# A change to a kernel

A Trainium2 kernel in raw Bass. Each change is traced through the code before it is run; then its result is given, and at the end why.

## The inputs

From the reference program:

~~~python
D_MODEL = 2048
BATCH = 1
SEQ = 256
DEPTH = 4
N_MIXERS = 4
N_SSD = (DEPTH + 3) // 4
N_FOX = (DEPTH + 2) // 4
N_MLA = (DEPTH + 1) // 4
N_S5 = DEPTH // 4
ALPHA = (2.0 * DEPTH) ** 0.25
BETA = (8.0 * DEPTH) ** -0.25
LN_EPS = 1e-5
RMS_EPS = 1e-6
Q_BLOCK = 128
SSD_EXPAND = 2
SSD_D_INNER = SSD_EXPAND * D_MODEL
SSD_HEADDIM = 64
SSD_HEADS = SSD_D_INNER // SSD_HEADDIM
SSD_GROUPS = 8
SSD_STATE = 128
SSD_CONV = 4
SSD_CHUNK = 128
SSD_CONV_DIM = SSD_D_INNER + 2 * SSD_GROUPS * SSD_STATE
SSD_IN_DIM = SSD_D_INNER + SSD_CONV_DIM + SSD_HEADS
DT_PROJ_SCALE = 0.1
FOX_HEADS = 16
FOX_HEAD_DIM = D_MODEL // FOX_HEADS
FOX_WIDTH = FOX_HEADS * FOX_HEAD_DIM
FOX_IN_DIM = 4 * FOX_WIDTH + FOX_HEADS
FGATE_PROJ_SCALE = 0.1
MLA_HEADS = 16
MLA_Q_RANK = 512
MLA_KV_RANK = 512
MLA_NOPE = 128
MLA_ROPE = 64
MLA_V = 128
MLA_WIDTH = MLA_HEADS * MLA_V
MLA_IN_DIM = MLA_Q_RANK + MLA_KV_RANK + MLA_ROPE + MLA_WIDTH
ROPE_BASE = 10000.0
S5_WIDTH = D_MODEL
S5_GROUP = 16
def setup_inputs(seed=0):
    out = dict(first_inputs(seed))
    for name, value in second_inputs(seed + 1).items():
        if name != "x":
            out[name + "_2"] = value
    return out
def setup_inputs(seed=0):
    import zlib
    import numpy as np
    out = dict(_drawn_inputs(seed))
    spreads = {}
    factors = {'ssd_conv_b': 5.59,
     'ssd_norm_w': 8.0,
     'mla_q_norm': 8.0,
     'mla_kv_norm': 8.0,
     's5_lambda_re': 64.0,
     's5_lambda_im': 64.0,
     's5_log_step': 64.0,
     's5_b_re': 64.0,
     's5_b_im': 64.0,
     's5_c_re': 64.0,
     's5_c_im': 64.0,
     's5_d': 6.666,
     's5_w_glu': 2.892,
     's5_b_glu': 8.0,
     'g_mix_2': 3.149,
     'diff_lambda_2': 4.531,
     'diff_subln_2': 5.566,
     'g_cross_2': 8.0,
     'g_mem_2': 8.0,
     'g_ffn_2': 4.094,
     'conv_b_2': 28.654,
     'g_final_2': 7.703}
    for name, (base, spread) in spreads.items():
        noise = np.random.default_rng([zlib.crc32(name.encode()), seed]).standard_normal(out[name].shape)
        drawn = base * np.exp(spread * noise) if base else spread * noise
        out[name] = jnp.asarray(drawn.astype(out[name].dtype))
    for name, factor in factors.items():
        out[name] = (out[name] * factor).astype(out[name].dtype)
    return out
~~~

## The kernel

This version passes the check below. Parts that the changes do not touch are left out, as marked.

~~~python
from contextlib import ExitStack
import numpy as np
import concourse.bass as bass
from concourse import mybir
F32 = mybir.dt.float32
F32R = mybir.dt.float32r
I32 = mybir.dt.int32
ACT = mybir.ActivationFunctionType
ALU = mybir.AluOpType
AX = mybir.AxisListType
P = 128
T = 256
TT = T // P
D = 2048
# ... lines 15 to 19 left out
LEAD = 3
# ... lines 21 to 29 left out
CHUNKS5 = 16
FOX_SLOT = SSD_GROUPS * 16 + 1
MLA_SLOT = FOX_SLOT + 4 * 20 + 1
S5_SLOT = MLA_SLOT + 9 + 4 * 12
CKV_SLOT = S5_SLOT + 64
MIX_SLOT = CKV_SLOT + 8
# ... lines 36 to 40 left out
    at = [0]
# ... lines 42 to 154 left out
C_ID, C_TRI, C_TRIQ, C_ONES = 0, 128, 256, 384
# ... lines 156 to 160 left out
CONSTS = C_NHALF + 64
# ... lines 162 to 187 left out
def arrays(w):
# ... lines 189 to 192 left out
    con, hot, add = shape_constants()
# ... lines 194 to 225 left out
class At:
    def __init__(self, first, step=0, it=None):
        self.first, self.step, self.it = first, step, it
    def plus(self, k):
        return At(self.first + k, self.step, self.it)
    def over(self, k):
        assert self.step % k == 0
        return At(self.first // k, self.step // k, self.it)
    def times(self, k):
        return At(self.first * k, self.step * k, self.it)
    def value(self):
        return self.first if self.it is None else self.it * self.step + self.first
def wait(engine, sem, at, k=0):
    at = at.plus(k) if isinstance(at, At) else At(at + k)
    if at.it is not None:
        assert at.step + at.first > 0
        engine.wait_ge(sem, at.value())
    elif at.first > 0:
        engine.wait_ge(sem, at.first)
class Claims:
# ... lines 246 to 253 left out
    def claim(self, pair):
        if self.it is None:
            self.used[pair] += 1
            return At(self.used[pair] - 1)
        self.local[pair] += 1
        return At(self.used[pair] - self.start * self.step[pair] + self.local[pair] - 1, self.step[pair], self.it)
# ... lines 260 to 262 left out
def program(nc, a, keep):
    def sb(name, shape, dt=F32, within=keep):
        return within.enter_context(nc.sbuf_tensor(name, shape, dt))
    def sem(name):
        return keep.enter_context(nc.semaphore(name))
    acc = sb("acc", [P, TT, D])
    XH = sb("XH", [P, KC, T], F32R)
    XL = sb("XL", [P, KC, T], F32R)
    with ExitStack() as loads:
        raw = sb("raw", [P, RING, SLOT], F32, loads)
    WL = sb("WL", [P, RING, SLOT], F32R)
# ... lines 274 to 276 left out
    con = sb("con", [P, CONSTS])
# ... lines 278 to 294 left out
    ident = con[:, C_ID:C_ID + P]
    tri = con[:, C_TRI:C_TRI + P]
    triq = con[:, C_TRIQ:C_TRIQ + P]
# ... lines 298 to 330 left out
    with ExitStack() as s:
# ... lines 332 to 371 left out
        with ExitStack() as s2:
            toep = sb("toep", [P, 16, 384], within=s2)
            with ExitStack() as s3:
                rows2 = sb("rows2", [P, D], within=s3)
# ... lines 376 to 381 left out
            cprob = toep_row[:, 0:D].rearrange("p (h q k) -> p h q k", h=MEM_HEADS, q=TT)
            cprobT = toep_row[:, D:2 * D].rearrange("p (h n) -> p h n", h=MEM_HEADS)
# ... lines 384 to 391 left out
    with ExitStack() as s:
# ... lines 393 to 403 left out
        d5 = sb("d5", [P, CHUNKS5], within=s)
# ... lines 405 to 412 left out
        rows5 = con[:, C_TRI:C_MASK].rearrange("p (k j r i) -> p k j r i", k=2, j=4, r=3)
# ... lines 414 to 422 left out
    bank = [banks[:, i, :] for i in range(8)]
# ... lines 424 to 427 left out
    direct_dram = nc.dram_tensor("direct_scratch", [CHUNKS5, P, P], F32, kind="Internal").ap()
# ... lines 429 to 431 left out
    hi_ready = sem("hi_ready")
    lo_ready = sem("lo_ready")
    slots_used = sem("slots_used")
# ... lines 435 to 441 stand in the diff
    xh_ready = sem("xh_ready")
    xl_ready = sem("xl_ready")
# ... lines 444 to 470 left out
    x_silu = sem("x_silu")
    back_done = sem("back_done")
# ... lines 473 to 479 stand in the diff
    decay_ready = sem("decay_ready")
    m_ready = sem("m_ready")
# ... lines 482 to 524 left out
    direct_ready = sem("direct_ready")
    direct_stored = sem("direct_stored")
    rows_ready = sem("rows_ready")
    turns_stored = sem("turns_stored")
    turns_loaded = [sem(f"turns_loaded{i}") for i in range(2)]
    trig_ready = sem("trig_ready")
# ... lines 531 to 537 stand in the diff
    y5h_ready = sem("y5h_ready")
# ... lines 539 to 545 stand in the diff
    gnat_ready = sem("gnat_ready")
    unat2_ready = sem("unat2_ready")
    gT_done = sem("gT_done")
# ... lines 549 to 578 left out
    def slot_width(n):
# ... lines 580 to 582 left out
        r = n.first + n.step - MIX_SLOT
        if not 0 <= r < CROSS_SLOT - MIX_SLOT:
            return SLOT
        return 4 * 384 if r < 8 or (r - 8) % 12 < 8 else 2 * N
    EARLY = {x + LEAD for x in (FOX_SLOT, MLA_SLOT, S5_SLOT, MIX_SLOT, CROSS_SLOT, FFN_SLOT)}
    def split_high(act, n, early=False):
        if n.it is None and (n.first >= SLOTS or (n.first in EARLY and not early)):
            return
        wait(act, raw_loaded[n.first % RING], n.over(RING).times(16), 16)
        wait(act, slots_used, n, 1 - PARTS)
        at = slice(0, slot_width(n))
        nc.scalar.activation(WH[:, n.first % PARTS, at], raw[:, n.first % RING, at], ACT.Copy).then_inc(hi_ready, 1)
    def split_low(dve, n, early=False):
        if n.it is None and (n.first >= SLOTS or (n.first in EARLY and not early)):
            return
        wait(dve, hi_ready, n, 1)
        at = slice(0, slot_width(n))
        nc.vector.tensor_tensor(WL[:, n.first % RING, at], raw[:, n.first % RING, at],
                                WH[:, n.first % PARTS, at].bitcast(F32), ALU.subtract).then_inc(lo_ready, 1)
    def first_lows(pool, slot, r):
        pool.wait_ge(src_ready, 4 * (r - 1) + 2)
        for n in range(slot, slot + (1 if slot == S5_SLOT else 2)):
            low_in_halves(pool, n)
    def low_in_halves(pool, n):
# ... lines 607 to 609 left out
        for lo in (0, half):
            at = slice(lo, lo + half)
# ... lines 612 to 614 left out
    def products(pe, n, chunks, width, pair, first, last, xh=XH, xl=XL, k0=0, cols=None, done=True, only=None,
                 tts=range(TT)):
        wait(pe, lo_ready, n, 1)
        place, low = n.first % PARTS, n.first % RING
        wh = WH[:, place, 0:chunks * width].rearrange("p (k n) -> p k n", k=chunks)
        wl = WL[:, low, 0:chunks * width].rearrange("p (k n) -> p k n", k=chunks)
        lo, hi = cols or (0, width)
        for k in only or range(chunks):
            for tt in tts:
                out = pairs[pair][tt][:, lo:hi]
                at = slice(tt * P, tt * P + P)
                start, stop = first and k == 0, last and k == chunks - 1
                nc.tensor.matmul(out, xh[:, k0 + k, at], wh[:, k, lo:hi], start=start, stop=False)
                nc.tensor.matmul(out, xh[:, k0 + k, at], wl[:, k, lo:hi], start=False, stop=False)
                ins = nc.tensor.matmul(out, xl[:, k0 + k, at], wh[:, k, lo:hi], start=False, stop=stop)
        if done:
            ins.then_inc(slots_used, 1)
        return ins
    def products_across(pe, n, pair, s, ks=range(4)):
# ... lines 634 to 637 left out
        for k in ks:
            for c in range(4):
                out = banks[:, 2 * pair + c // 2, (c % 2) * T:(c % 2) * T + T]
                at = slice(c * P, c * P + P)
# ... lines 642 to 645 left out
        if ks[-1] == 3:
            ins.then_inc(slots_used, 1)
    def out_products_of(pe, claims, n, c, pair, chunks=4, first=0):
        wait(pe, free[pair], claims.claim(pair))
        products(pe, n.plus(c), chunks, N, pair, True, True, YH, YL, k0=first)
    def begin_half(pe, claims, slot, chunks, begun, c, upto):
        if begun[c] == 0 and c % 2 == 0:
            wait(pe, free[c // 2], claims.claim(c // 2))
        half_products(pe, At(slot + c), chunks, bank[c][:, :], 0, range(begun[c], upto))
        begun[c] = upto
    def last_products(pe, claims, slot, i, source, chunks=4, begun=(0, 0, 0, 0), turn_second=None, beside=None):
        for tt in range(TT):
            for c in range(4):
# ... lines 659 to 664 left out
                if c % 2 == 0 and (tt or not begun[c]):
                    wait(pe, free[c // 2], claims.claim(c // 2))
                rest = range(0 if tt else begun[c], chunks)
                half_products(pe, At(slot + c), chunks, bank[c][:, :], tt, rest).then_inc(slots_used if tt else half_done, 1)
                if tt == 1 and c == 2 and i is not None:
                    turn_groups(pe, i, source, 0, 2)
        if i is not None:
            turn_groups(pe, i, source, 2, 4)
    def half_products(pe, n, chunks, out, tt, ks):
# ... lines 674 to 677 left out
        at = slice(tt * P, tt * P + P)
# ... lines 679 to 683 left out
    def first_products(pe, claims, n, width, pair, i, source, ends=True):
        wait(pe, free[pair], claims.claim(pair))
        for s in range(2):
            pe.wait_ge(xl_ready, 8 * i + s + 1)
            products(pe, n.plus(s), 4, width, pair, s == 0, False, k0=4 * s, tts=(0,), done=False)
        turn_groups(pe, i, source, 4, 6)
        for s in range(2):
            pe.wait_ge(xl_ready, 8 * i + 4 + s + 1)
            products(pe, n.plus(s), 4, width, pair, s == 0, False, k0=4 * s, tts=(1,))
            turn_groups(pe, i, source, 6 + s, 7 + s)
        pe.wait_ge(xl_ready, 8 * i + 7)
        products(pe, n.plus(2), 4, width, pair, False, False, k0=8)
# ... lines 696 to 701 stand in the diff
            dve.wait_ge(half_done, half_count[0])
        else:
            dve.wait_ge(slots_used, slot + c + 1)
        at = acc[:, tt, c * N:c * N + N]
        ins = nc.vector.tensor_tensor(at, at, bank[c][:, :], ALU.add)
        if c % 2:
            ins.then_inc(free[c // 2], 1)
# ... lines 709 to 711 left out
    def add_out(dve, n, c, pair):
        wait(dve, slots_used, n, c + 1)
        for tt in range(TT):
            at = acc[:, tt, c * N:c * N + N]
            ins = nc.vector.tensor_tensor(at, at, pairs[pair][tt][:, :], ALU.add)
        ins.then_inc(free[pair], 1)
    def evacuate(act, dst, pair, n, width=N):
        wait(act, slots_used, n, 1)
        for tt in range(TT):
            ins = nc.scalar.activation(dst[:, tt, 0:width], pairs[pair][tt][:, 0:width], ACT.Copy)
        ins.then_inc(free[pair], 1)
# ... lines 723 to 727 left out
    def narrow_products(pe, n, out):
# ... lines 729 to 736 left out
        ins.then_inc(slots_used, 1)
    def keep_busy(pe, out, count):
        for _ in range(count):
            nc.tensor.transpose(out, ident, ident)
    def turn_groups(pe, i, source, lo, hi):
# ... lines 742 to 749 stand in the diff
            for k in range(4):
                ins = nc.tensor.transpose(bank[4 + q % 4][:, k * P:k * P + P],
                                          rows_of(source, tt, slice((c + k) * P, (c + k + 1) * P)), ident)
            ins.then_inc(xt_done, 1)
    def turn_high(act, i, lo=0, hi=8):
        for q in range(lo, hi):
            tt, c = q // 4, 4 * (q % 4)
            if i == 5:
                act.wait_ge(slots_used, CKV_SLOT + 2 * (q % 4) + 2)
            act.wait_ge(xt_done, 8 * i + q + 1)
            nc.scalar.activation(XH[:, c:c + 4, tt * P:tt * P + P],
                                 bank[4 + q % 4][:, :].rearrange("p (k t) -> p k t", k=4), ACT.Copy).then_inc(xh_ready, 1)
    def turn_low(dve, i, lo=0, hi=8):
        for q in range(lo, hi):
            tt, c = q // 4, 4 * (q % 4)
            dve.wait_ge(xh_ready, 8 * i + q + 1)
            at = (slice(None), slice(c, c + 4), slice(tt * P, tt * P + P))
            nc.vector.tensor_tensor(XL[at], bank[4 + q % 4][:, :].rearrange("p (k t) -> p k t", k=4),
                                    XH[at].bitcast(F32), ALU.subtract).then_inc(xl_ready, 1)
    def scale_residual(dve):
        for tt in range(TT):
            nc.vector.tensor_scalar(acc[:, tt, :], acc[:, tt, :], ALPHA, None, ALU.mult)
        dve.drain()
    turn_after = {0: 0, 1: 0, 2: 1, 3: 2, 4: 3, 5: 5, 6: 6, 7: 7}
    HALVES = [(tt, slice(h * D // 2, (h + 1) * D // 2)) for tt in range(TT) for h in range(2)]
    def statistics(dve, source, c):
        dve.drain()
        for tt in range(TT):
            nc.vector.bn_stats(stats[:, tt, c, :], source[:, tt, c * N:c * N + N])
    def last_out(dve, slot, i, norm, begun=False, low_second=None, beside=None):
# ... lines 780 to 790 left out
        if i is not None:
            turn_low(dve, i, 0, 2)
        add_half(dve, slot, 1, 3)
        norm(dve, 1)
        if i is not None:
            turn_low(dve, i, 2, 6)
            dve.wait_ge(lo_ready, slot + 3 + LEAD)
            split_low(dve, At(slot + 3 + LEAD))
            turn_low(dve, i, 6, 7)
            split_low(dve, At(slot + 4 + LEAD), True)
            turn_low(dve, i, 7, 8)
    def last_splits(act, slot, i, begun=False):
# ... lines 803 to 805 left out
        if i is not None:
            turn_high(act, i, 0, 2)
        split_high(act, At(slot + 2 + LEAD))
        if i is not None:
            turn_high(act, i, 2, 4)
        split_high(act, At(slot + 3 + LEAD))
        if i is not None:
            turn_high(act, i, 4, 6)
            split_high(act, At(slot + 4 + LEAD), True)
            turn_high(act, i, 6, 8)
    def aggregate(dve, tt, of=stats):
# ... lines 817 to 837 left out
        def norm(dve, tt, of=stats):
# ... lines 839 to 856 left out
        for tt in range(TT):
# ... lines 858 to 873 left out
    def ssd_tensor(pe, claims):
# ... lines 875 to 888 left out
        def turn_half(g, tt):
            wait(pe, normed, g, 1 + tt)
            for k in range(4):
                ins = nc.tensor.transpose(bank[6 + k // 2][:, (k % 2) * T + tt * P:(k % 2) * T + tt * P + P],
                                          yn[:, tt, k * P:k * P + P], ident)
# ... lines 894 to 903 left out
        def group(g, n, first, last):
            wait(pe, free[1], claims.claim(1))
            for s in range(4):
                products(pe, n.plus(s), 4, N, 1, s == 0, s == 3, k0=4 * s)
# ... lines 908 to 911 left out
            wait(pe, free[0], claims.claim(0))
            products(pe, n.plus(4), 4, N, 0, True, False)
# ... lines 914 to 919 left out
            for k in range(6):
                for tt in range(TT):
                    source = natx[:, tt, k * P:k * P + P] if k < 4 else natbc[:, tt, (k - 4) * P:(k - 3) * P]
                    ins = nc.tensor.transpose(bank[4 + k // 2][:, (k % 2) * T + tt * P:(k % 2) * T + tt * P + P],
                                              source, ident)
            ins.then_inc(turned, 1)
            for s in range(1, 4):
                products(pe, n.plus(4 + s), 4, N, 0, False, s == 3, k0=4 * s)
            wait(pe, x_silu, g, 1)
            for tt in range(TT):
                for k in range(4):
                    nc.tensor.transpose(bank[4 + tt][:, k * P:k * P + P], xc[:, k, tt * P:tt * P + P], ident)
            nc.tensor.transpose(bank[6][:, 0:P], xc[:, 4, 0:P], ident).then_inc(back_done, 1)
# ... lines 933 to 937 left out
            if first:
                wait(pe, free[1], claims.claim(1))
            for c in range(3):
                if first:
                    products(pe, o.plus(c), 4, 256, 1, c == 0, False, k0=4 * c)
# ... lines 943 to 947 left out
            if first:
                products(pe, o.plus(3), 4, 256, 1, False, True, k0=12)
# ... lines 950 to 955 left out
            nc.tensor.matmul(bank[4][:, :], xc[:, 5, P:T], state[:, :], start=True, stop=True).then_inc(yoff_done, 1)
            if not first and not last:
# ... lines 958 to 964 stand in the diff
            group(At(i), At(1 + 16 * i), False, False)
        group(At(SSD_GROUPS - 1), At(1 + 16 * (SSD_GROUPS - 1)), False, True)
        pe.wait_ge(yl_ready, SSD_GROUPS)
        last_products(pe, claims, FOX_SLOT - 4, 1, acc, turn_second=lambda: turn_half(At(SSD_GROUPS - 1), 1))
# ... lines 969 to 1076 left out
    def ssd_vector(dve):
        dve.wait_ge(params_loaded, 16 * 5)
        nc.vector.tensor_scalar(hrow[:, :], hrow[:, :], 0.5, None, ALU.mult)
        def time_steps(n):
            wait(dve, slots_used, n, 1)
# ... lines 1082 to 1176 left out
        def weighted(g, k):
            c, half = k // 2, k % 2
            wait(dve, decay_ready, g.times(4), k + 1)
            nc.vector.tensor_tensor(em[:, c, 4 * half:4 * half + 4, :], decay[:, k % 2, :, :],
                                    cbm[:, c:c + 1, :].to_broadcast([P, 4, P]), ALU.mult).then_inc(m_ready, 1)
        def group(g, n, first, last):
            if g.it is None:
                xs = slice(4 * g.first, 4 * g.first + 4)
                bc = slice(32 + g.first, 48, 8)
# ... lines 1186 to 1236 left out
            dve.drain()
            nc.vector.tensor_tensor(by_head(xdte[:, :]), by_head(xdt[:, 0, :]), wide(heads(ea[:, 0, :], g)),
# ... lines 1239 to 1245 stand in the diff
            o = n.plus(8)
            if first:
# ... lines 1248 to 1332 left out
        for tt in range(TT):
# ... lines 1334 to 1349 left out
        for j, at in enumerate((0, K_AT[kind])):
# ... lines 1351 to 1389 left out
        for tt in range(TT):
            ins = nc.tensor.transpose(bank[7][:, T + tt * P:T + tt * P + P], yh[:, tt, :], ident)
        ins.then_inc(headT_done, 1)
    def head_to_sbuf(act, m, p, pair, n, kind):
        wait(act, slots_used, n, 1)
        wait(act, head_ready, m, -1)
        for tt in range(TT):
            ins = nc.scalar.activation(nat[:, p, tt, 0:WIDTH[kind]], pairs[pair][tt][:, 0:WIDTH[kind]], ACT.Copy)
        ins.then_inc(free[pair], 1)
# ... lines 1399 to 1476 left out
        for tt in range(TT):
# ... lines 1478 to 1495 left out
        for tt in range(TT):
# ... lines 1497 to 1503 left out
    def fox_tensor(pe, claims):
# ... lines 1505 to 1514 left out
        def body(m, n, first):
            o = 0
            for h in range(4):
# ... lines 1518 to 1521 left out
                else:
                    wait(pe, free[pair], claims.claim(pair))
# ... lines 1524 to 1550 left out
    def last_heads_tensor(pe, claims, m, kind, slot, i, source, chunks=4, begun=None):
# ... lines 1552 to 1620 left out
    def fox_vector(dve):
        def forget_gates(n):
            dve.wait_ge(params_loaded, 16 * 6)
            wait(dve, slots_used, n, 1)
# ... lines 1625 to 1687 left out
    def mla_tensor(pe, claims):
        first_products(pe, claims, At(MLA_SLOT), N, 0, 2, acc)
        wait(pe, free[1], claims.claim(1))
# ... lines 1691 to 1694 left out
        wait(pe, free[1], claims.claim(1))
        products(pe, At(z), 4, N, 1, True, False)
        pe.wait_ge(kpe_rows, 1)
        for tt in range(TT):
# ... lines 1699 to 1712 left out
        for tt in range(TT):
# ... lines 1714 to 1718 left out
        def up_queries(n, pair):
            wait(pe, free[pair], claims.claim(pair))
# ... lines 1721 to 1741 left out
        def body(m, n):
# ... lines 1743 to 1747 left out
            wait(pe, free[1], claims.claim(1))
# ... lines 1749 to 1888 left out
    def mla_vector(dve):
# ... lines 1890 to 1896 left out
        for tt in range(TT):
# ... lines 1898 to 1915 left out
        dve.wait_ge(slots_used, MLA_SLOT + 9)
# ... lines 1917 to 2041 left out
    def s5_tensor(pe, claims):
        def across(i, ks=range(4)):
            pair, s = BLOCK5[i]
            if s == 0 and ks[0] == 0:
                wait(pe, free[pair], claims.claim(pair))
            if i >= 32 and ks[0] == 0:
                pe.wait_ge(y5l_ready, s + 1)
            products_across(pe, At(S5_SLOT + i), pair, s, ks)
        def turn_inputs(c):
# ... lines 2051 to 2053 left out
            for x in range(2):
                for j in range(4):
                    ins = nc.tensor.transpose(bank[4 + 2 * x][:, j * P:j * P + P],
                                              bs5[:, x, j, :, :].rearrange("p s i -> p (s i)"), ident)
# ... lines 2058 to 2068 left out
        def direct_of(c):
            pe.wait_ge(csel_ready, c + 1)
            pe.wait_ge(wb_ready, c + 1)
            for x in range(2):
                for j in range(4):
                    ins = nc.tensor.matmul(bank[4][32 * j:32 * j + 32, 0:P], bs5[:, x, j, 0, :],
                                           cs5[:, x, j, 0:4, :].rearrange("p n i -> p (n i)"),
                                           start=x == 0, stop=x == 1)
            ins.then_inc(direct_done, 1)
        def outputs_of(c):
            pe.wait_ge(state_made, c + 1)
            pe.wait_ge(direct_ready, 16 * 4 * (c + 1))
# ... lines 2081 to 2089 left out
        pe.wait_ge(xl_ready, 25)
        keep_busy(pe, bank[4][:, 0:P], 60)
        turn_groups(pe, 3, acc, 4, 6)
        for i in range(4):
            pe.wait_ge(xl_ready, 28 + i + 1)
            across(i)
            if i < 2:
                turn_groups(pe, 3, acc, 6 + i, 7 + i)
        turn_inputs(0)
# ... lines 2099 to 2107 stand in the diff
            outputs_of(c)
            across(i + 1, (2,))
            if c + 1 < CHUNKS5:
# ... lines 2111 to 2114 left out
        def outs(j, i, swap=0):
            pe.wait_ge(o5l_ready, j + 1)
            for c in range(4):
                out_products_of(pe, claims, At(S5_SLOT + i), c, (c + swap) % 2)
        def gate(j, i, pair):
            wait(pe, free[pair], claims.claim(pair))
            for s in range(4):
                products_across(pe, At(S5_SLOT + i + s), pair, s)
# ... lines 2123 to 2129 left out
        for c in range(4):
            out_products_of(pe, claims, At(S5_SLOT + 56), c, c % 2)
            if c == 1:
                pe.wait_ge(rvec_ready, 1)
                turn_groups(pe, 4, memory, 0, 4)
        turn_groups(pe, 4, memory, 4, 8)
# ... lines 2136 to 2138 left out
    def s5_scalar(act):
        n = S5_SLOT
# ... lines 2141 to 2149 left out
        def ring(c):
            nc.scalar.activation(ring5[:, :, 1:64], co5[:, R4, 4 * c:4 * c + 4].unsqueeze(2).to_broadcast([P, 4, 63]),
# ... lines 2152 to 2165 left out
        def rows_of_chunk(c):
            four = slice(4 * c, 4 * c + 4)
# ... lines 2168 to 2185 left out
        def highs(q):
            nc.scalar.activation(XH[:, 4 * q:4 * q + 4, :], uy5[:, 4 * q:4 * q + 4, :], ACT.Copy).then_inc(y5h_ready, 1)
        def keep_z(b):
            act.wait_ge(slots_used, n + 16 + 4 * b + 4)
            pair = b % 2
            nc.scalar.activation(z5[:, 4 * b:4 * b + 4, :].rearrange("p c t -> p (c t)"),
                                 banks[:, 2 * pair:2 * pair + 2, :].rearrange("p b n -> p (b n)"),
                                 ACT.Copy).then_inc(free[pair], 1)
# ... lines 2194 to 2201 left out
        act.wait_ge(slots_used, n + 4)
        stack(0, (0, 1), range(16))
        act.drain().then_inc(u4_ready, 1)
# ... lines 2205 to 2214 stand in the diff
                trig(c + 1)
                ring(c + 1)
            if c == 0:
                stack(0, (2, 3), range(16))
            if c == 1:
                stack(0, (3, 4), range(16)).then_inc(free[0], 1)
            b = c // 2
            if 2 <= c < 8:
                if c % 2 == 0:
                    act.wait_ge(slots_used, n + 4 * b + 4)
                    stack(b, (0, 4), range(8))
                else:
                    stack(b, (0, 4), range(8, 16)).then_inc(free[b % 2], 1)
# ... lines 2228 to 2232 left out
            if c + 1 < CHUNKS5:
# ... lines 2234 to 2243 left out
        highs(3)
# ... lines 2245 to 2249 left out
        def glu(j, pair, last):
            nc.scalar.activation(tz5[:, :, :], z5[:, 4 * j:4 * j + 4, :], ACT.Tanh, scale=0.5).then_inc(ztanh_ready, 1)
            act.wait_ge(slots_used, n + last + 1)
# ... lines 2253 to 2255 left out
            ins.then_inc(free[pair], 1)
            act.drain().then_inc(gtanh5_ready, 1)
        def high_gated(j, last):
            act.wait_ge(o5_ready, j + 1)
            if last:
                act.wait_ge(slots_used, n + last)
# ... lines 2262 to 2279 left out
        turn_high(act, 4, 0, 4)
# ... lines 2281 to 2283 left out
        turn_high(act, 4, 4, 8)
        split_to(66)
    def s5_vector(dve):
        n = S5_SLOT
# ... lines 2288 to 2292 left out
        def select(target, kind, powers, t1, t2, c):
            four = slice(4 * c, 4 * c + 4)
            shape = [P, 4, powers, 32]
            re, im = (pows5[:, x, 0:powers, kind, four].rearrange("p n j -> p j n").unsqueeze(3).to_broadcast(shape)
                      for x in range(2))
            lo, hi = (rows5[:, kind, :, r:r + 2, :].rearrange("p j r i -> p j (r i)").unsqueeze(2).to_broadcast(shape)
# ... lines 2299 to 2304 left out
            for h in range(2):
                at = slice(64 * h, 64 * h + 64)
# ... lines 2307 to 2320 left out
        def scan(c):
            dve.wait_ge(v_done, c + 1)
            dve.wait_ge(trig_ready, c + 1)
# ... lines 2324 to 2331 stand in the diff
            dve.wait_ge(ring_ready, c + 1)
# ... lines 2333 to 2339 stand in the diff
            if c:
                dve.wait_ge(y5_done, c)
            one, two, three, four = (q4[:, i, :].rearrange("p (j k) -> p j k", j=4)[:, :, 0:63] for i in range(4))
            nc.vector.tensor_tensor(x5[:, 0, :, 1:64], one, four, ALU.subtract)
            nc.vector.tensor_tensor(x5[:, 1, :, 1:64], two, three, ALU.add)
            dve.drain().then_inc(state_made, 1)
        def direct(c):
            dve.wait_ge(direct_done, c + 1)
            if c:
                dve.wait_ge(direct_stored, 16 * c)
            nc.vector.scalar_tensor_tensor(dn5[:, 0:32], jump5[:, :], d5[:, c:c + 1], bank[4][:, 0:32], ALU.mult, ALU.add)
            nc.vector.tensor_copy(dn5[:, 32:P], bank[4][:, 32:P])
            dve.drain().then_inc(direct_copied, 1)
        def lows(q):
            dve.wait_ge(y5h_ready, q + 1)
            at = (slice(None), slice(4 * q, 4 * q + 4), slice(None))
            nc.vector.tensor_tensor(XL[at], uy5[at], XH[at].bitcast(F32), ALU.subtract).then_inc(y5l_ready, 1)
# ... lines 2357 to 2363 left out
        for q in range(4):
            at = slice(32 * q, 32 * q + 32)
# ... lines 2366 to 2375 stand in the diff
            split_low(dve, At(n + 8 + 2 * c))
            if c + 1 < CHUNKS5:
                output_tables(c + 1)
        lows(3)
# ... lines 2380 to 2384 left out
        def gate(j):
            dve.wait_ge(ztanh_ready, j + 1)
            nc.vector.scalar_tensor_tensor(tz5[:, :, :], tz5[:, :, :], 1.0, z5[:, 4 * j:4 * j + 4, :], ALU.add, ALU.mult)
# ... lines 2388 to 2394 stand in the diff
            dve.wait_ge(o5h_ready, j + 1)
            nc.vector.tensor_tensor(YL[:, :, :], q5[:, :, :], YH[:, :, :].bitcast(F32), ALU.subtract).then_inc(o5l_ready, 1)
        memory_norm = rms_norm(4, memory, memory)
        def add_outs(j, i, swap=0):
            for c in range(4):
# ... lines 2400 to 2403 left out
                elif c == 2:
                    turn_low(dve, 4, 0, 4)
# ... lines 2406 to 2426 left out
        for c in range(4):
            split_to(60 + c + LEAD)
            if c == 0:
                turn_low(dve, 4, 4, 8)
            add_out(dve, At(slot), c, c % 2)
            statistics(dve, acc, c)
# ... lines 2433 to 2509 left out
    def s5_pool(pool):
# ... lines 2511 to 2521 left out
        def place_direct(c):
# ... lines 2523 to 2528 left out
            for q in range(4):
                pool.dma_start(dt5[32 * q:32 * q + 32, :, 32 * (3 - q):P],
                               direct_dram[c].rearrange("(j i) w -> i j w", j=4)[:, :, 0:32 * (q + 1)]).then_inc(direct_ready, 16)
# ... lines 2532 to 2534 left out
    def memory_tensor(pe, claims):
        for j in range(2):
            wait(pe, free[j], claims.claim(j))
        for s in range(4):
            pe.wait_ge(xl_ready, 36 + s + 1)
            for j in range(2):
                products(pe, At(CKV_SLOT + 2 * s + j), 4, N, j, s == 0, s == 3, k0=4 * s)
        wait(pe, free[1], claims.claim(1))
# ... lines 2543 to 2549 left out
    def memory_scalar(act):
# ... lines 2551 to 2563 left out
        ins.then_inc(free[1], 1)
# ... lines 2565 to 2577 left out
        for tt in range(TT):
# ... lines 2579 to 2586 left out
    def memory_pool(pool):
        rows = a["mem"].rearrange("(t p) d -> p t d", p=P)
        pool.wait_ge(state_made, CHUNKS5)
        for tt in range(TT):
# ... lines 2591 to 2596 left out
        def store_rows(quarters):
            for q in quarters:
                pool.dma_start(rvec_dram[8 * q:8 * q + 8, :, :].rearrange("p h i -> h p i"),
                               rvec[:, :].unsqueeze(1).to_broadcast([MIX_HEADS, 8, N])).then_inc(rvec_stored, 16)
        store_rows((0,))
        pool.wait_ge(slots_used, S5_SLOT + 48)
        store_rows((1,))
        pool.wait_ge(slots_used, S5_SLOT + 50)
# ... lines 2605 to 2607 left out
        pool.wait_ge(slots_used, S5_SLOT + 54)
# ... lines 2609 to 2619 left out
        for i in range(4):
            if i:
                pool.wait_ge(slots_used, CKV_SLOT - 4 + i)
# ... lines 2623 to 2629 left out
        for i in range(5, 8):
            pool.wait_ge(slots_used, CKV_SLOT - 2 + i)
# ... lines 2632 to 2634 left out
    def mix_tensor(pe, claims):
        def body(m, n, kind, before, first):
            for h in range(2):
# ... lines 2638 to 2640 left out
                wait(pe, free[h], claims.claim(h))
# ... lines 2642 to 2738 left out
    def cross_tensor(pe, claims):
# ... lines 2740 to 2780 left out
        first_products(pe, claims, n, N, 0, 6, src, ends=False)
        products(pe, n.plus(3), 4, N, 0, False, True, k0=12, tts=(0,), done=False).then_inc(cq_half, 1)
        products(pe, n.plus(3), 4, N, 0, False, True, k0=12, tts=(1,), done=False, only=(0, 1))
        turn_query(0)
        products(pe, n.plus(3), 4, N, 0, False, True, k0=12, tts=(1,), only=(2, 3))
# ... lines 2786 to 2799 left out
    def cross_scalar(act):
# ... lines 2801 to 2805 left out
        act.wait_ge(slots_used, CROSS_SLOT + 4)
        nc.scalar.activation(nat[:, 0, 1, :], bank[1][:, :], ACT.Copy).then_inc(free[0], 1)
        act.drain().then_inc(cq_nat, 1)
        for tt in range(TT):
# ... lines 2810 to 2823 left out
    def cross_vector(dve):
# ... lines 2825 to 2843 left out
        def scaled(tt):
            dve.wait_ge(cpv_done, tt + 1)
            nc.vector.tensor_tensor(nat[:, 0, tt, :].rearrange("p (h n) -> p h n", n=P),
                                    value_bank(tt).rearrange("p (h n) -> p h n", n=P),
                                    csum[:, :, tt:tt + 1].to_broadcast([P, MEM_HEADS, P]), ALU.mult).then_inc(co_nat, 1)
# ... lines 2849 to 2880 left out
    def ffn_tensor(pe, claims):
# ... lines 2882 to 2897 left out
        def body(i, n, first, last=False):
            if first:
                first_products(pe, claims, n, N, 0, 7, src)
            else:
                wait(pe, free[0], claims.claim(0))
# ... lines 2903 to 2911 left out
            else:
                wait(pe, free[1], claims.claim(1))
# ... lines 2914 to 2917 left out
            if not first:
                for c in range(1, 4):
                    out_products_of(pe, claims, n.plus(4), c, 1 - c % 2)
                wait(pe, free[1], claims.claim(1))
# ... lines 2922 to 2924 left out
            if last:
                products(pe, u.plus(3), 4, N, 1, False, True, k0=12, tts=(0,), done=False).then_inc(up_half, 1)
# ... lines 2927 to 2940 left out
    def ffn_scalar(act):
# ... lines 2942 to 2948 left out
        def body(i, n, first, last=False):
# ... lines 2950 to 2966 left out
            if last:
# ... lines 2968 to 2970 left out
                wait(act, slots_used, u, 4)
                nc.scalar.activation(natu[:, 1, :], bank[3][:, :], ACT.Copy).then_inc(free[1], 1)
# ... lines 2973 to 2984 left out
        nc.scalar.activation(src[:, 1, D // 2:D], src[:, 1, D // 2:D], ACT.Copy, scale=powout[:, 1:2]).then_inc(scaled, 1)
    def ffn_vector(dve):
# ... lines 2987 to 3010 left out
        def last_half():
# ... lines 3012 to 3023 left out
            nc.vector.tensor_scalar(src[:, 1, 0:D // 2], src[:, 1, 0:D // 2], powout[:, 1:2], None,
                                    ALU.mult).then_inc(src_ready, 1)
        def body(i, n, first):
            dve.drain()
            at = i.times(4)
            at = slice(at.first, at.first + 4) if at.it is None else bass.ds(at.value(), 4)
# ... lines 3030 to 3074 left out
            add_half(dve, SLOTS - 4, 0, c)
        rms_norm(9, acc, src)(dve, 0)
        last_half()
# ... lines 3078 to 3085 stand in the diff
                wait(sp, slots_used, n, 1 - RING)
            source = a["stream"][n.first:n.first + 1] if n.it is None else a["stream"][bass.ds(n.value(), 1)]
            sp.dma_start(raw[:, n.first % RING, 0:width],
                         source[:, :, 0:width].rearrange("s p n -> (s p) n")).then_inc(raw_loaded[n.first % RING], 16)
        def load_each(first, after):
            for n in range(first, after):
                load(At(n))
        def load_run(first, period, count):
# ... lines 3094 to 3107 stand in the diff
        sp.wait_ge(src_ready, 34)
        sp.dma_start(a["y"][0:P, :], src[:, 0, :]).then_inc(out_stored, 16)
        sp.wait_ge(src_ready, 35)
        sp.dma_start(a["y"][P:T, 0:D // 2], src[:, 1, 0:D // 2]).then_inc(out_stored, 16)
        sp.wait_ge(scaled, 1)
        sp.dma_start(a["y"][P:T, D // 2:D], src[:, 1, D // 2:D]).then_inc(out_stored, 16)
# ... lines 3114 to 3121 stand in the diff
        pool.dma_start(cw[:, :, :], a["ssd_taps"]).then_inc(params_loaded, 16)
        pool.dma_start(nw[:, :], a["ssd_norm"]).then_inc(params_loaded, 16)
# ... lines 3124 to 3149 left out
        norm_powers(pool, S5_SLOT, 3)
# ... lines 3151 to 3159 left out
        load_norm(pool, 9)
        pool.dma_start(fw[:, :, :], a["ff_taps"]).then_inc(fw_loaded, 16)
# ... lines 3162 to 3173 stand in the diff
        s5_scalar(act)
        memory_scalar(act)
        turn_high(act, 5, 0, 6)
        split_high(act, At(MIX_SLOT + LEAD), True)
        turn_high(act, 5, 6, 8)
        mix_scalar(act)
        cross_scalar(act)
# ... lines 3181 to 3192 stand in the diff
        fox_vector(dve)
        dve.wait_ge(xt_done, 24)
# ... lines 3195 to 3198 left out
        turn_low(dve, 5, 0, 6)
        split_low(dve, At(MIX_SLOT + LEAD), True)
        turn_low(dve, 5, 6, 8)
        mix_vector(dve)
        cross_vector(dve)
        ffn_vector(dve)
# ... lines 3205 to 3211 stand in the diff
        s5_tensor(pe, claims)
        memory_tensor(pe, claims)
# ... lines 3214 to 3216 left out
def kernel(**inputs):
# ... lines 3218 to 3224 left out
    a["y"] = nc.dram_tensor("out_y", (T, D), F32, kind="ExternalOutput").ap()
    build(nc, a)
    result = run_bass_kernel_spmd(nc, [ins], core_ids=[0])
    return result.results[0]["out_y"].reshape(1, T, D)
~~~

## The check

Each version is built for the chip and then run in the instruction-level simulator with its race detector on. The run must end, and the outputs must be finite and agree with the reference within bounds. A version can fail by a data race, a semaphore race, a deadlock, NaN or inf, wrong values, a read of memory that it has not written, or a refusal by the build. The simulator fills memory that was never written with NaN and refuses most reads of bytes that still belong to an earlier tile.

## Change 1, to the kernel above

~~~diff
--- before.py
+++ after.py
@@ -435,7 +435,7 @@
     free = [sem("pair0_free"), sem("pair1_free")]
     params_loaded = sem("params_loaded")
     ident_loaded = sem("ident_loaded")
-    x_loaded = [sem(f"x_loaded{tt}") for tt in range(TT)]
+    x_loaded = [[sem(f"x_loaded{tt}{h}") for h in range(2)] for tt in range(TT)]
     norm_loaded = sem("norm_loaded")
     src_ready = sem("src_ready")
     xt_done = sem("xt_done")
@@ -473,7 +473,6 @@
     bnat_ready = sem("bnat_ready")
     xdt_ready = sem("xdt_ready")
     cb_done = sem("cb_done")
-    cb_ready = sem("cb_ready")
     acs_stored = sem("acs_stored")
     arow_loaded = sem("arow_loaded")
     seg_ready = sem("seg_ready")
@@ -531,7 +530,6 @@
     ring_ready = sem("ring_ready")
     v_done = sem("v_done")
     v_read = sem("v_read")
-    scanned = sem("scanned")
     state_made = sem("state_made")
     y5_done = sem("y5_done")
     y5_read = sem("y5_read")
@@ -539,7 +537,6 @@
     y5l_ready = sem("y5l_ready")
     ztanh_ready = sem("ztanh_ready")
     gtanh5_ready = sem("gtanh5_ready")
-    glu_read = sem("glu_read")
     o5_ready = sem("o5_ready")
     o5h_ready = sem("o5h_ready")
     o5l_ready = sem("o5l_ready")
@@ -696,6 +693,23 @@
         pe.wait_ge(xl_ready, 8 * i + 8)
         if ends:
             products(pe, n.plus(3), 4, width, pair, False, True, k0=12)
+    def opening(pe, claims):
+        pe.wait_ge(ident_loaded, 16)
+        keep_busy(pe, bank[4][:, 0:P], 16)
+        turn_groups(pe, 0, acc, 0, 2)
+        wait(pe, free[0], claims.claim(0))
+        for s in range(2):
+            pe.wait_ge(xl_ready, s + 1)
+            products(pe, At(s), 4, 256, 0, s == 0, False, k0=4 * s, tts=(0,), done=False)
+            turn_groups(pe, 0, acc, 2 + s, 3 + s)
+        turn_groups(pe, 0, acc, 4, 6)
+        for s in range(2):
+            pe.wait_ge(xl_ready, 4 + s + 1)
+            products(pe, At(s), 4, 256, 0, s == 0, False, k0=4 * s, tts=(1,))
+            turn_groups(pe, 0, acc, 6 + s, 7 + s)
+        for s in range(2, 4):
+            pe.wait_ge(xl_ready, 4 + s + 1)
+            products(pe, At(s), 4, 256, 0, False, s == 3, k0=4 * s)
     def add_half(dve, slot, tt, c):
         if tt == 0:
             half_count[0] += 1
@@ -742,8 +756,7 @@
         for q in range(lo, hi):
             tt, c = q // 4, 4 * (q % 4)
             if i == 0:
-                pe.wait_ge(x_loaded[tt], 16)
-                pe.wait_ge(ident_loaded, 16)
+                pe.wait_ge(x_loaded[tt][c // 8], 16)
             else:
                 pe.wait_ge(src_ready, 4 * turn_after[i] + 2 * tt + c // 8 + 1)
             wait(pe, xl_ready, 8 * i + q - 3)
@@ -958,7 +971,7 @@
                 wait(pe, free[0], claims.claim(0))
                 for s in range(4):
                     products(pe, n.plus(12 + s), 4, 256, 0, s == 0, s == 3, k0=4 * s)
-        first_products(pe, claims, At(0), 256, 0, 0, acc)
+        opening(pe, claims)
         narrow_products(pe, At(4), bank[7][:, 0:T])
         group(At(0), At(5), True, False)
         for i in range(1, SSD_GROUPS - 1):
@@ -1239,7 +1252,7 @@
                                     ALU.mult).then_inc(xdt_ready, 1)
             wait(dve, cb_done, g, 1)
             nc.vector.tensor_tensor(cbm[:, :, :], bank[7][:, 0:T].rearrange("p (c t) -> p c t", c=TT),
-                                    triq.unsqueeze(1).to_broadcast([P, TT, P]), ALU.mult).then_inc(cb_ready, 1)
+                                    triq.unsqueeze(1).to_broadcast([P, TT, P]), ALU.mult)
             seg(g, 0)
             split_low(dve, n.plus(7 + LEAD))
             weighted(g, 0)
@@ -2099,9 +2112,11 @@
         for c in range(CHUNKS5):
             i = 4 + 2 * c
             if c == 0:
+                direct_of(c)
                 across(i)
             inputs_of(c)
-            direct_of(c)
+            if c:
+                direct_of(c)
             if c:
                 across(i)
             across(i + 1, (0, 1))
@@ -2205,10 +2220,13 @@
         turned_inputs(0)
         stack(0, (1, 2), range(16))
         for c in range(CHUNKS5):
+            if c == 13:
+                act.wait_ge(slots_used, n + 30)
+                highs(0)
+                highs(1)
             if c == 14:
-                act.wait_ge(slots_used, n + 32)
-                for q in range(3):
-                    highs(q)
+                act.wait_ge(slots_used, n + 31)
+                highs(2)
             split_high(act, At(n + 7 + 2 * c))
             if c + 1 < CHUNKS5:
                 rows_of_chunk(c + 1)
@@ -2324,8 +2342,10 @@
             cos, sin = (trig5[:, x:x + 1, :].to_broadcast([P, 2, T]) for x in range(2))
             v = bank[5].rearrange("p (x t) -> p x t", x=2)
             nc.vector.tensor_tensor(w5[:, 0:2, :], v, cos, ALU.mult)
+            if c:
+                direct(c)
             nc.vector.tensor_tensor(w5[:, 2:4, :], v, sin, ALU.mult).then_inc(v_read, 1)
-            direct(c)
+            dve.drain()
             nc.vector.tensor_tensor(w5[:, 0, :], w5[:, 0, :], w5[:, 3, :], ALU.add)
             nc.vector.tensor_tensor(w5[:, 1, :], w5[:, 1, :], w5[:, 2, :], ALU.subtract)
             dve.drain()
@@ -2333,7 +2353,7 @@
             for x in range(2):
                 ins = nc.vector.tensor_tensor_scan(w5[:, 2 + x, :], ring5[:, :, :].rearrange("p j k -> p (j k)"), w5[:, x, :],
                                                    0.0, ALU.mult, ALU.add)
-            dve.drain().then_inc(scanned, 1)
+            dve.drain()
             nc.vector.tensor_tensor(q4[:, 0:2, :], w5[:, 2:4, :], cos, ALU.mult)
             nc.vector.tensor_tensor(q4[:, 2:4, :], w5[:, 2:4, :], sin, ALU.mult)
             dve.drain()
@@ -2366,10 +2386,14 @@
             nc.vector.tensor_copy(jump5[at, :], ident[at, 32 * q:32 * q + 32])
         dve.drain()
         for c in range(CHUNKS5):
+            if c == 0:
+                direct(c)
+            scan(c)
+            if c == 13:
+                lows(0)
+                lows(1)
             if c == 14:
-                for q in range(3):
-                    lows(q)
-            scan(c)
+                lows(2)
             split_low(dve, At(n + 7 + 2 * c))
             if c + 1 < CHUNKS5:
                 input_tables(c + 1)
@@ -2388,7 +2412,7 @@
             dve.drain()
             dve.wait_ge(gtanh5_ready, j + 1)
             nc.vector.scalar_tensor_tensor(q5[:, :, :], q5[:, :, :], 1.0, uy5[:, 4 * j:4 * j + 4, :], ALU.add, ALU.mult)
-            dve.drain().then_inc(glu_read, 1)
+            dve.drain()
             nc.vector.scalar_tensor_tensor(q5[:, :, :], q5[:, :, :], 0.25, tz5[:, :, :], ALU.mult, ALU.mult)
             dve.drain().then_inc(o5_ready, 1)
         def low_gated(j):
@@ -3078,8 +3102,9 @@
     block = keep.enter_context(nc.Block())
     @block.sync
     def _(sp):
-        def load_x(tt):
-            sp.dma_start(acc[:, tt, :], a["x"][tt * P:tt * P + P, :]).then_inc(x_loaded[tt], 16)
+        def load_x(tt, h):
+            at = slice(h * D // 2, (h + 1) * D // 2)
+            sp.dma_start(acc[:, tt, at], a["x"][tt * P:tt * P + P, at]).then_inc(x_loaded[tt][h], 16)
         def load(n):
             width = slot_width(n)
             if n.it is not None or n.first >= RING:
@@ -3094,14 +3119,23 @@
             with sp.Fori(0, count) as it:
                 for s in range(period):
                     load(At(first + s, period, it))
-        load_x(0)
-        load_each(0, 2)
-        load_x(1)
-        load_each(2, 17)
+        sp.dma_start(ident, a["con"][:, C_ID:C_ID + P]).then_inc(ident_loaded, 16)
+        load(At(0))
+        load_x(0, 0)
+        load(At(1))
+        load_x(0, 1)
+        load_x(1, 0)
+        load(At(2))
+        load_x(1, 1)
+        load_each(3, 17)
         load_run(17, 48, (SSD_GROUPS - 2) // 3)
         load_each(113, 119)
-        load_run(119, 12, 18)
-        load_each(335, MIX_SLOT + 8)
+        load_run(119, 12, 13)
+        load_each(275, S5_SLOT + 10)
+        for c in range(CHUNKS5):
+            sp.wait_ge(direct_ready, 16 * 4 * (c + 1))
+            load_each(S5_SLOT + 10 + 2 * c, S5_SLOT + 12 + 2 * c)
+        load_each(S5_SLOT + 10 + 2 * CHUNKS5, MIX_SLOT + 8)
         load_run(MIX_SLOT + 8, 12, MIX_HEADS // 2 - 1)
         load_each(CROSS_SLOT - 4, FFN_SLOT)
         load_run(FFN_SLOT, 12, 11)
@@ -3114,8 +3148,7 @@
         sp.wait_ge(out_stored, 48)
     @block.gpsimd
     def _(pool):
-        pool.dma_start(ident, a["con"][:, C_ID:C_ID + P]).then_inc(ident_loaded, 16)
-        pool.wait_ge(x_loaded[1], 16)
+        pool.wait_ge(x_loaded[1][1], 16)
         pool.dma_start(con[:, C_TRI:CONSTS], a["con"][:, C_TRI:CONSTS]).then_inc(params_loaded, 16)
         pool.dma_start(hrow[:, :], a["ssd_rows"].rearrange("o h -> (o h)").partition_broadcast(P)).then_inc(params_loaded, 16)
         pool.dma_start(hcol[:, :], a["ssd_cols"]).then_inc(params_loaded, 16)
@@ -3162,12 +3195,13 @@
         norm_powers(pool)
     @block.scalar
     def _(act):
-        turn_high(act, 0, 0, 4)
-        for n in range(LEAD):
-            split_high(act, At(n))
-        turn_high(act, 0, 4, 6)
-        split_high(act, At(LEAD))
+        split_high(act, At(0))
+        turn_high(act, 0, 0, 2)
+        split_high(act, At(1))
+        turn_high(act, 0, 2, 6)
+        split_high(act, At(2))
         turn_high(act, 0, 6, 8)
+        split_high(act, At(3))
         ssd_scalar(act)
         fox_scalar(act)
         mla_scalar(act)
@@ -3181,12 +3215,13 @@
         ffn_scalar(act)
     @block.vector
     def _(dve):
-        turn_low(dve, 0, 0, 4)
-        for n in range(LEAD):
-            split_low(dve, At(n))
-        turn_low(dve, 0, 4, 6)
-        split_low(dve, At(LEAD))
+        split_low(dve, At(0))
+        turn_low(dve, 0, 0, 2)
+        split_low(dve, At(1))
+        turn_low(dve, 0, 2, 6)
+        split_low(dve, At(2))
         turn_low(dve, 0, 6, 8)
+        split_low(dve, At(3))
         ssd_vector(dve)
         dve.wait_ge(xt_done, 16)
         scale_residual(dve)
@@ -3205,7 +3240,6 @@
     @block.tensor
     def _(pe):
         claims = Claims()
-        turn_groups(pe, 0, acc, 0, 4)
         ssd_tensor(pe, claims)
         fox_tensor(pe, claims)
         mla_tensor(pe, claims)
~~~

### Trace

1. The hunks, in diff order.
- `x_loaded` becomes a 2×2 list. `cb_ready`, `scanned` and `glu_read` disappear with their increments.
- `opening` is new: PE work on banks 0, 1 and 4 to 7, with `xl_ready`, `slots_used` and `xt_done`.
- `turn_groups` waits on `x_loaded[tt][c // 8]` and drops its ident wait.
- `ssd_tensor` calls `opening`.
- S5 PE: `direct_of(0)` moves ahead of `across(4)` and `inputs_of(0)`.
- S5 ACT: `highs(0)` and `highs(1)` move to c=13, `highs(2)` waits for n+31.
- S5 DVE: `direct(c)` moves between the two v products (before `scan` for c=0), a drain is added, and `lows` move.
- SP: x arrives in four pieces, ident comes first, and S5 loads are gated by `direct_ready`.
- Pool: the ident DMA leaves. The ACT and DVE opening orders change.

2. Do the x pieces match the reads? q gives c = 0, 4, 8, 12, so `c // 8` is 0, 0, 1, 1. `load_x(tt, h)` writes columns 1024h to 1024h+1023, which are chunks 0–7 or 8–15. Group q=1 reads chunks 4–7 (piece 0) and q=2 reads 8–11 (piece 1). Each piece has its own semaphore and one DMA of 16, and the Trainium skill (DMA: Bandwidth & Descriptors) says the full 16 means all data landed. Closed for both tt.

3. Who writes ident before `keep_busy`? SP's first DMA, and `opening` starts with `pe.wait_ge(ident_loaded, 16)`. Later DVE reads of ident come after PE-produced counts. The 16 transposes write bank 4, then q=0 rewrites it on the same engine; ACT reads it only after `xt_done` ≥ 1.

4. Does the opening hang? PE turns q=0,1. ACT does split 0, highs 0,1, split 1; DVE does the same with lows. That yields lo_ready 2 and xl_ready 2 with no further PE work.
- PE: `products(At(0))` for tt 0 needs lo 1 and xl 1, then q=2. `At(1)` needs lo 2 and xl 2, then q=3. Then q=4 and q=5 need xl 1 and 2 (`8 * i + q - 3`).
- ACT and DVE take q=2..5, giving xl 6. PE needs xl 5 for slot 0 on tt 1, then turns q=6 (xl 3), xl 6 for slot 1, then q=7 (xl 4).
- Slot 2 is split before q=6,7 are copied; slot 3 after. PE then needs xl 7 with lo 3, and xl 8 with lo 4.
The value of PARTS is left out. Even with 2, split 2 waits for slots_used 1, which PE reaches from xl 5, and split 3 waits for 2, which PE reaches from xl 6. No cycle.

5. Are the opening sums right? tt 0 accumulates in bank 0 and tt 1 in bank 1. `start` is set once per bank, at s=0, k=0; `stop` comes at s=3. Transposes use banks 4–7, so they clear no accumulation bits there. `slots_used` rises once per slot: slots 0 and 1 only on the tt 1 pass, 2 and 3 on both. XH chunks 8–11 for tt 0 come from q=2, below xl 7. Closed.

6. `cb_ready`, `scanned`, `glu_read`: no printed line waits on them. The drains that carried two of them stay, and the `cbm` write keeps its place.

7. Does `direct_of(0)` overwrite bank 4 while ACT still reads the turned inputs? `turn_inputs(0)` writes banks 4 and 6. Previously `inputs_of(0)` stood between. `direct_of` itself waits for `csel_ready` 1 and `wb_ready` 1. bs5 must already have been ready for the transposes, so `wb_ready` fits as the mark of ACT's copy. Its increment is left out, so this is not fully confirmed; no printed line contradicts it.

8. DVE for c=0: `direct(0)` waits for direct_done 1, which PE gives before `across(4)`. jump5 was drained just before the loop. For c=1: products into w5[0:2], then `direct(1)` (direct_done 2, direct_stored 16), then w5[2:4] with `v_read`. Did the old drain inside `direct` protect the add? It did, and the new `dve.drain()` after the second product takes that job, covering both halves. PE gives direct_done c+1 without needing v_read c+1, so no cycle. Bank 5 is released only after its second read.

9. Can `highs` overwrite XH that PE still reads? BLOCK5 is left out, but `keep_z` waits for `n + 16 + 4 * b + 4`, four slots a block, so the last block is i=28..31 with s=0..3. Count n+30 means i=29 is done: s=0 and 1, XH chunks 0–7. n+31 covers s=2, chunks 8–11. For `highs(3)`, i=31 must be done: the removed n+32 wait needs a replacement. `keep_z(3)` itself waits for n+32, its call being unprinted. Also chunk 15's output must reach uy5, and `outputs_of(15)` follows `across(31)` on PE, whose matmuls finish in program order. Closed. `lows` follow `y5h_ready`, so XL is ordered too.

10. Do the moved `lows` hang PE? At c=14, PE does `inputs_of(14)` and `direct_of(14)` before `across(32)`, which asks y5l ≥ s+1. `lows(0)` and `lows(1)` came after `scan(13)`. `scan(14)` needs v_done 15, direct_done 15 and y5_done 14, all ahead of `across(32)`, so `lows(2)` is reached even if i=33 needs it. ACT's n+30 at c=13 asks for i=29, finished in PE's c=12 tail, fed by `split_low(At(n + 31))` in DVE's c=12. No cycle.

11. SP numbers: FOX 129, MLA 210, S5 267, CKV 331, MIX 339. `load_run(119, 12, 13)` ends at 275; then 275–276; pairs 277+2c, 278+2c to 308; then 309–346. No gap or repeat. Before the wait for 64(c+1), slots up to 276+2c are requested. Chunk c splits only 274+2c and 275+2c, and direct(c)'s tables come from chunk c−1, needing at most 273+2c. At c=0: loaded 276, needed 275. At c=15: loaded 306, needed 305. No deadlock.

12. Can the next chunk's DMAs fill the count 64(c+1)? PE waits for the same value before reading dt5 in `outputs_of(c)`. dt5 is one buffer, so its refill must follow that read; the pool wait itself is left out. Then chunk c+1 increments come only after 64(c+1) is complete, and SP's wait has one meaning.

13. Forecast: no certain fault found. The riskiest new access is `direct_of(0)` writing bank 4 ahead of `inputs_of(0)`, held by `pe.wait_ge(wb_ready, c + 1)`; next comes `highs(3)` without n+32, held by PE order and `keep_z`. A pass is expected, with a race at bank 4 as the alternative.

Verdict before the run: it passes the check (chance of passing: 82 in 100).

### Result

The version passed the check. It also gave the right result on a Trainium2 chip.

## Why change 1 passed

A near version failed with a data race:

~~~text
RaceCondition: Single-core race (core 0)
WRITE(raw) without proper synchronization with prior op WRITE(WL) which is DVE instruction #2026, but this WRITE is only synchronized with DVE instructions through #2016. The current op is SDMA packets on HWDGE queue of SP (qSPDynamicHW) engines 0,1,2,3,4,5,6,7,8,9,10,11,12,13,14,15 (#340 on engine 0).
Prior Instruction I-8033 : DVE TensorTensor wait:S[hi_ready]>=332 out=[dt.float32r@WL_set+2048:[[12288, 128], [1, 2048]]] in=[dt.float32@raw_set+2048:[[12288, 128], [1, 2048]], dt.float32@WH_set+6144:[[8192, 128], [1, 2048]]] op=AluOpType.subtract  update:S[lo_ready]++1
[cut]
~~~

From that version to this one:

~~~diff
--- before.py
+++ after.py
@@ -3131,6 +3131,6 @@
         load_run(17, 48, (SSD_GROUPS - 2) // 3)
         load_each(113, 119)
-        load_run(119, 12, 18)
-        load_each(335, S5_SLOT + 10)
+        load_run(119, 12, 13)
+        load_each(275, S5_SLOT + 10)
         for c in range(CHUNKS5):
             sp.wait_ge(direct_ready, 16 * 4 * (c + 1))
~~~

The change's easiest place to break was the SP load schedule. `load` reads `n` into `raw[:, n.first % RING, ...]`, guarded by `wait(sp, slots_used, n, 1 - RING)`, so each slot must be loaded once and in order. Here `load_run(119, 12, 13)` covers 119 to 274, `load_each(275, S5_SLOT + 10)` covers 275 and 276, and the chunk loop covers 277 to 308. The rest follows once.

The near version kept `load_run(119, 12, 18)`, which already covers 119 to 334. Its `load_each(335, S5_SLOT + 10)` is empty, since S5_SLOT + 10 is 277. The loop then loads 277 again. The message's shapes give a ring of 12288/2048 = 6 places, so that load waits for `slots_used` 272, and the loop before it for `direct_ready` 64, both long since met, and it lands in place 277 % 6 = 1.

The blamed DVE write waits for `hi_ready` 332, so it is `split_low` of slot 331, also place 1. The message shows `raw` and `WL` overlap there. SP issues 1 ident, 4 x and 335 slot loads first, so #340 counted from zero is likely the repeat of 277. The deciding rule is from the code: the wait protects a place only if slot numbers rise without repeats.

The trace in hindsight. Step 11 decided it: "No gap or repeat" recounts correctly, and the repeat is exactly what the near version had. Step 13 ranked the bank 4 order as riskiest and did not name the load schedule.

Step 10 is false where it says i=29 is "fed by `split_low(At(n + 31))` in DVE's c=12". Slot n+29 is split by `split_low(dve, At(n + 7 + 2 * c))` at c=11; the conclusion stands.

Left-out lines carried step 7 (the increment of `wb_ready`), step 9 (`BLOCK5` and the calls of `keep_z`) and step 12 (the refill wait for dt5). The pass settles these for the simulator, and the chip's right result is one observation.

To carry over. When a load loop over a ring of slots is split to insert waits, add up first, period and count of each run and check that every slot is loaded once and in rising order. A ring wait computed from the slot number does not protect a place against a repeated, older slot.
